# A change to a kernel

A Trainium2 kernel in Tile. Each change is traced through the code before it is run; then its result is given, and at the end why.

## The inputs

From the reference program:

~~~python
D_MODEL = 2048
BATCH = 1
SEQ = 1024
DEPTH = 1
MEM_LEN = 256
EPS = 1e-6
Q_BLOCK = 128
NEG_BIG = 1e9
MLA_HEADS = 8
MLA_NOPE = 128
MLA_ROPE = 64
MLA_V = 128
MLA_Q_RANK = 512
MLA_KV_RANK = 512
ROPE_THETA = 10000.0
NSA_HEADS = 4
NSA_DK = 192
NSA_DV = 128
CMP_LEN = 32
CMP_STRIDE = 16
SLC_LEN = 64
SLC_TOPN = 16
WIN = 512
MEM_HEADS = 4
MEM_DH = 128
MLA_WIDTH = MLA_HEADS * MLA_V
NSA_WIDTH = NSA_HEADS * NSA_DV
MEM_WIDTH = MEM_HEADS * MEM_DH
MIX_WIDTH = MLA_WIDTH + NSA_WIDTH + MEM_WIDTH
IN_SPLITS = (
    MLA_Q_RANK, MLA_KV_RANK, MLA_ROPE, MLA_WIDTH,
    NSA_HEADS * NSA_DK, NSA_DK, NSA_DV, NSA_DK, NSA_DV,
    NSA_DK, NSA_DV, 3 * NSA_HEADS, NSA_WIDTH,
    MEM_WIDTH, MEM_WIDTH,
)
D_IN = sum(IN_SPLITS)
kernel_name = "hybrid_mla_nsa_memory_block"
_drawn_inputs = setup_inputs
def setup_inputs(seed: int = 0) -> dict:
    key = jax.random.key(seed)
    ks = jax.random.split(key, 20)
    def nrm(k, shape, scale):
        return jax.random.normal(k, shape, jnp.float32) * scale
    def gain(k, shape):
        return 1.0 + 0.01 * jax.random.normal(k, shape, jnp.float32)
    return {
        "x": nrm(ks[0], (BATCH, SEQ, D_MODEL), 1.0),
        "mem": nrm(ks[1], (BATCH, MEM_LEN, D_MODEL), 1.0),
        "norm_g": gain(ks[2], (DEPTH, D_MODEL)),
        "w_in": nrm(ks[3], (DEPTH, D_MODEL, D_IN), D_MODEL ** -0.5),
        "q_norm_g": gain(ks[4], (DEPTH, MLA_Q_RANK)),
        "w_uq": nrm(ks[5], (DEPTH, MLA_Q_RANK, MLA_HEADS * (MLA_NOPE + MLA_ROPE)), MLA_Q_RANK ** -0.5),
        "kv_norm_g": gain(ks[6], (DEPTH, MLA_KV_RANK)),
        "w_ukv": nrm(ks[7], (DEPTH, MLA_KV_RANK, MLA_HEADS * (MLA_NOPE + MLA_V)), MLA_KV_RANK ** -0.5),
        "cmp_pe_k": nrm(ks[8], (DEPTH, CMP_LEN, NSA_DK), 0.02),
        "cmp_pe_v": nrm(ks[9], (DEPTH, CMP_LEN, NSA_DV), 0.02),
        "cmp_w1k": nrm(ks[10], (DEPTH, CMP_LEN * NSA_DK, NSA_DK), (CMP_LEN * NSA_DK) ** -0.5),
        "cmp_w2k": nrm(ks[11], (DEPTH, NSA_DK, NSA_DK), NSA_DK ** -0.5),
        "cmp_w1v": nrm(ks[12], (DEPTH, CMP_LEN * NSA_DV, NSA_DV), (CMP_LEN * NSA_DV) ** -0.5),
        "cmp_w2v": nrm(ks[13], (DEPTH, NSA_DV, NSA_DV), NSA_DV ** -0.5),
        "mem_norm_g": gain(ks[14], (DEPTH, D_MODEL)),
        "w_mem_kv": nrm(ks[15], (DEPTH, D_MODEL, 2 * MEM_WIDTH), D_MODEL ** -0.5),
        "w_out": nrm(ks[16], (DEPTH, MIX_WIDTH, D_MODEL), MIX_WIDTH ** -0.5),
        "final_norm_g": gain(ks[17], (D_MODEL,)),
    }
def setup_inputs(seed=0):
    import zlib
    import numpy as np
    out = dict(_drawn_inputs(seed))
    spreads = {}
    factors = {'norm_g': 8.0,
     'q_norm_g': 8.0,
     'kv_norm_g': 8.0,
     'cmp_pe_k': 8.0,
     'cmp_pe_v': 64.0,
     'cmp_w1k': 4.211,
     'cmp_w2k': 4.26,
     'mem_norm_g': 8.0,
     'final_norm_g': 31.896}
    for name, (base, spread) in spreads.items():
        noise = np.random.default_rng([zlib.crc32(name.encode()), seed]).standard_normal(out[name].shape)
        drawn = base * np.exp(spread * noise) if base else spread * noise
        out[name] = __import__('jax').numpy.asarray(drawn.astype(out[name].dtype))
    for name, factor in factors.items():
        out[name] = (out[name] * factor).astype(out[name].dtype)
    return out
~~~

## The kernel

This version passes the check below. Parts that the changes do not touch are left out, as marked.

~~~python
from contextlib import ExitStack
import concourse.bass as bass
from concourse import mybir
from concourse._compat import with_exitstack
F32 = mybir.dt.float32
F32R = mybir.dt.float32r
AF = mybir.ActivationFunctionType
ALU = mybir.AluOpType
AX = mybir.AxisListType
P = 128
SEQ = 1024
DM = 2048
KT = DM // P
NQ = SEQ // P
EPS = 1e-6
BIG = 1e30
QS_MLA = 192.0 ** -0.5
QS_NSA = 192.0 ** -0.5
QS_MEM = 128.0 ** -0.5
SLOPES = [2.0 ** (-2.0 * (h + 1)) for h in range(4)]
KW = 1088
T_CQ = 0
T_CKV = 4
T_KCR = 8
T_KC = 9
T_VC = 10
T_KS = 11
T_KW = 12
T_KSW = 13
T_QM = 14
T_QN = 18
T_QNR = 22
T_ZMLA = 24
T_ZNSA = 32
T_ZMEM = 36
N_TILES = 40
def chunks(w):
    if w <= 512:
        return [(0, w, max(w, 256))]
    f = 384 if w == 640 else 512
    return [(0, f, f), (f, w - f, w - f)]
@with_exitstack
def hybrid_block_kernel(ctx: ExitStack, tc, a, out):
    nc = tc.nc
    V, S, G, PE = nc.vector, nc.scalar, nc.gpsimd, nc.tensor
    cst = ctx.enter_context(tc.tile_pool(name="cst", bufs=1))
    sb = ctx.enter_context(tc.tile_pool(name="sb", bufs=1))
    ps = ctx.enter_context(tc.tile_pool(name="ps", bufs=1, space=bass.MemoryType.PSUM))
    dr = ctx.enter_context(tc.tile_pool(name="dr", bufs=1, space=bass.MemoryType.DRAM))
    uid = [0]
    def nm(s):
        uid[0] += 1
        return f"{s}_{uid[0]}"
    def big(dt=F32R):
        return sb.tile([P, 2048], dt, tag="big", bufs=16, name=nm("big"))
    def whl():
        return (sb.tile([P, KW], F32R, tag="wh", bufs=4, name=nm("wh"))[:, :1024],
                sb.tile([P, KW], F32R, tag="wl", bufs=4, name=nm("wl"))[:, :1024])
    def wraw():
        return sb.tile([P, 1024], F32, tag="wraw", bufs=2, name=nm("wraw"))
    def work(dt=F32):
        return sb.tile([P, 1024], dt, tag="work", bufs=4, name=nm("work"))
    def rs(dt=F32R):
        return sb.tile([P, 1024], dt, tag="rs", bufs=2, name=nm("rs"))
    def small():
        return sb.tile([P, 32], F32, tag="st", bufs=10, name=nm("st"))
    def psS():
        return ps.tile([P, 512], F32, tag="S", bufs=4, name=nm("S"))
    def psT():
        return ps.tile([P, 512], F32, tag="T", bufs=2, name=nm("T"))
    def psO():
        return ps.tile([P, 512], F32, tag="O", bufs=1, name=nm("O"))
    def psJ():
        return ps.tile([P, 512], F32, tag="J", bufs=1, name=nm("J"))
    def load(dst, src):
        nc.sync.dma_start(dst, src)
    def store(dst, src):
        nc.sync.dma_start(dst, src)
    def f(ap):
        return ap.bitcast(F32)
    def lo_of(dst, src, hi, scale=None):
        if scale is None:
            V.tensor_tensor(dst, src, f(hi), op=ALU.subtract)
        else:
            V.scalar_tensor_tensor(dst, src, scale, f(hi), op0=ALU.mult, op1=ALU.subtract)
    def split(hi, lo, src, scale=None):
        if scale is None:
            S.activation(hi, src, AF.Copy)
        else:
            S.activation(hi, src, AF.Copy, scale=scale)
        lo_of(lo, src, hi, scale)
    def mm3(dst, sh, sl, mh, ml, start, stop):
        PE.matmul(dst, sh, mh, start=start, stop=False)
        PE.matmul(dst, sh, ml, start=False, stop=False)
        PE.matmul(dst, sl, mh, start=False, stop=stop)
    def rsqrt(dst, v, s, dim):
        V.tensor_scalar(v, v, 1.0 / dim, EPS, op0=ALU.mult, op1=ALU.add)
        S.activation(s, v, AF.Sqrt)
        V.reciprocal(dst, s)
        V.tensor_tensor(s, v, dst, op=ALU.mult)
        V.tensor_tensor(s, s, dst, op=ALU.mult)
        V.tensor_scalar(s, s, -0.5, 1.5, op0=ALU.mult, op1=ALU.add)
        V.tensor_tensor(dst, dst, s, op=ALU.mult)
    def const(name, shape, dt=F32):
        t = cst.tile(shape, dt, tag=name, name=name)
        load(t, a[name])
        return t
    ng = const("ng", [P, KT])
    def dram(name, shape):
        return dr.tile(shape, F32, name=name)
# ... lines 111 to 117 left out
    qrh = [dram(f"qrh{g}", [P, SEQ]) for g in range(2)]
    qrl = [dram(f"qrl{g}", [P, SEQ]) for g in range(2)]
    ksd = dram("ks", [P, 2048])
    kwd = dram("kw", [P, 2048])
    kswh = dram("kswh", [P, SEQ])
    kswl = dram("kswl", [P, SEQ])
    vsd = dram("vs", [P, 2048])
    vwd = dram("vw", [P, 2048])
    kcd = dram("kc", [P, 256])
    kmd = dram("km", [P, 2048])
    vmd = dram("vm", [P, 2048])
    posd = dram("pos", [64, KW])
    alid = [dram(f"ali{h}", [64, SEQ]) for h in range(4)]
    roped = [dram(f"rope{h}", [64, SEQ]) for h in range(8)]
    zd = [dram(f"z{j}", [P, SEQ]) for j in range(16)]
    ogT = [dram(f"og{j}", [P, SEQ]) for j in range(16)]
    def keep_split(o, dst, n=1024):
        hi, lo = work(F32R), work(F32R)
        split(hi[:, :n], lo[:, :n], o)
        store(dst[0], f(hi[:, :n]))
        store(dst[1], f(lo[:, :n]))
    xt = []
    acc = rs(F32)
    nat = [t[:, :268] for t in (psS(), psS(), psS(), psS(), psT(), psT(), psO(), psJ())]
    for c in range(8):
        wr = wraw()
        load(wr[:, :536], a["w_nat"][c])
        wh, wl = whl()
        split(wh[:, :536], wl[:, :536], wr[:, :536])
        for k in (2 * c, 2 * c + 1):
            xr = work()
            load(xr, a["xT"][k])
            t = big()
            split(t[:, :1024], t[:, 1024:], xr, scale=ng[:, k:k + 1])
            if k == 0:
                S.activation(acc, xr, AF.Square)
            else:
                S.activation(xr, xr, AF.Square)
                G.tensor_tensor(acc, acc, xr, op=ALU.add)
            xt.append(t)
            o = 268 * (k % 2)
            for i in range(NQ):
                mm3(nat[i], t[:, i * P:(i + 1) * P], t[:, 1024 + i * P:1024 + (i + 1) * P],
                    wh[:, o:o + 268], wl[:, o:o + 268], k == 0, k == KT - 1)
    ones = const("ones", [P, P])
    vw = [work(), work(), work()]
    for i in range(NQ):
        d = vw[i // 3][:, (i % 3) * 268:(i % 3) * 268 + 268]
        if i % 2:
            S.activation(d, nat[i], AF.Copy)
        else:
            V.tensor_copy(d, nat[i])
    mg = const("mg", [P, KT])
    R = rs(F32)
    s0 = work()
    Tn = [psT(), psT()]
    rc = psO()
    rcol = cst.tile([P, NQ], F32, name="rcol")
    for n in range(2):
        PE.matmul(Tn[n], ones, acc[:, n * 512:(n + 1) * 512], start=True, stop=True)
    for i in range(NQ):
        PE.matmul(rc[:, 2 * i:2 * i + 2], acc[:, i * P:(i + 1) * P], ones[:, :2], start=True, stop=True)
    rc = rc[:, :16].rearrange("p (i t) -> p i t", t=2)[:, :, 0]
    rsqrt(rcol, rc, small()[:, :NQ], DM)
    for n in range(2):
        h = slice(n * 512, (n + 1) * 512)
        rsqrt(R[:, h], Tn[n], s0[:, h], DM)
    gates = cst.tile([P, NQ, 12], F32, name="gates")
    for n, i0 in enumerate((0, 3, 6)):
        m = min(3, NQ - i0)
        for i in range(i0, i0 + m):
            d = vw[n][:, (i - i0) * 268:(i - i0) * 268 + 268]
            V.tensor_scalar(d, d, rcol[:, i:i + 1], None, op0=ALU.mult)
        v3 = vw[n][:, :m * 268].rearrange("p (i c) -> p i c", c=268)
        S.activation(gates[:, i0:i0 + m, :], v3[:, :, 256:268], AF.Sigmoid)
        hi, lo = whl()
        hi, lo = [t[:, :m * 256].rearrange("p (i c) -> p i c", c=256) for t in (hi, lo)]
        split(hi, lo, v3[:, :, :256])
        for b, dst in enumerate((vsd, vwd)):
            for o, t in ((0, hi), (1024, lo)):
                store(dst[:, o + i0 * P:o + (i0 + m) * P].rearrange("p (i c) -> p i c", c=P), f(t[:, :, b * P:b * P + P]))
    macc = sb.tile([P, 264], F32, tag="z", bufs=2, name="macc")
    kps, vps = [psS() for _ in range(4)], [psJ(), psO()]
    for c in range(4):
        mr = wraw()
        load(mr, a["memT"][c])
        mh, ml = whl()
        for t in range(4):
            k = 4 * c + t
            q = slice(t * 256, t * 256 + 256)
            split(mh[:, q], ml[:, q], mr[:, q], scale=mg[:, k:k + 1])
        S.activation(mr, mr, AF.Square)
        for t in range(4):
            q = slice(t * 256, t * 256 + 256)
            if c == 0 and t == 0:
                G.tensor_copy(macc[:, :256], mr[:, q])
            else:
                G.tensor_tensor(macc[:, :256], macc[:, :256], mr[:, q], op=ALU.add)
        for t in range(4):
            k = 4 * c + t
            wr = wraw()
            load(wr, a["w_mem"][k])
            wh, wl = whl()
            split(wh, wl, wr)
            q = slice(t * 256, t * 256 + 256)
            for h in range(4):
                mm3(kps[h][:, :256], wh[:, h * P:h * P + P], wl[:, h * P:h * P + P],
                    mh[:, q], ml[:, q], k == 0, k == 15)
            for i in range(2):
                o = t * 256 + i * P
                mm3(vps[i], mh[:, o:o + P], ml[:, o:o + P], wh[:, 512:], wl[:, 512:], k == 0, k == 15)
    tm = psT()
    PE.matmul(tm[:, :256], ones, macc[:, :256], start=True, stop=True)
    for i in range(2):
        PE.matmul(tm[:, 256 + 2 * i:258 + 2 * i], macc[:, i * P:(i + 1) * P], ones[:, :2], start=True, stop=True)
    Rm = sb.tile([P, 264], F32, tag="z", bufs=2, name="Rm")
    sw = work()
    rsqrt(Rm[:, :260], tm[:, :260], sw[:, :260], DM)
    t = work()
    for h in range(4):
        q = slice(h * 256, h * 256 + 256)
        V.tensor_tensor(t[:, q], kps[h][:, :256], Rm[:, :256], op=ALU.mult)
    keep_split(t, (kmd[:, :1024], kmd[:, 1024:]))
    t = work()
    for i in range(2):
        V.tensor_scalar(t[:, i * 512:i * 512 + 512], vps[i], Rm[:, 256 + 2 * i:257 + 2 * i], None, op0=ALU.mult)
    keep_split(t, (vmd[:, :1024], vmd[:, 1024:]))
    ident = const("ident", [P, P])
    tri = const("tri", [P, P])
    win = const("win", [P, P])
    cmask = const("cmask", [P, NQ * 64])
    cm01 = const("cm01", [P, 64])
    sel = const("sel", [66, 128])
    qg = const("qg", [P, 4])
    kvg = const("kvg", [P, 4])
    def both(src, dst=None):
        raw = work() if dst is None else dst
        load(raw[:64], src)
        load(raw[64:], src)
        return raw
    def pos_rows():
        t = sb.tile([P, KW], F32R, tag="wh", bufs=4, name=nm("pos"))
        r = wraw()
        for o, n in ((0, 544), (544, 544)):
            load(r[:64, :n], a["posk"][:, o:o + n])
            S.activation(t[:64, o:o + n], r[:64, :n], AF.Copy)
        store(posd, f(t[:64]))
    def ali_rows():
        r = wraw()
        load(r[:64], a["post"])
        for h in range(4):
            t = work(F32R)
            S.activation(t[:64], r[:64], AF.Copy, scale=SLOPES[h])
            store(alid[h], f(t[:64]))
    pes = sb.tile([P, 96], F32, tag="pe", bufs=1, name="pes")
    load(pes, a["pes"])
    hid = sb.tile([P, 264], F32, tag="z", bufs=2, name="hid")
    cmp_ = {}
    def deint(o, key, pe):
        hi = sb.tile([P, KW], F32R, tag="wh", bufs=4, name=nm("dh"))
        lo = sb.tile([P, KW], F32R, tag="wl", bufs=4, name=nm("dl"))
        dh = hi[:, :1056].rearrange("p (l c) -> p l c", c=66)
        dl = lo[:, :1056].rearrange("p (l c) -> p l c", c=66)
        split(dh[:, :, :64], dl[:, :, :64], o.rearrange("p (c l) -> p l c", l=16))
        split(dh[:, :, 64:66], dl[:, :, 64:66], pe.rearrange("p (a l) -> p l a", a=2))
        cmp_[key] = (dh, dl)
    def kc_start():
        raw = work()
        load(raw, cmp_["kc"])
        deint(raw, "k", pes[:, :32])
        cmp_["Yk"] = psJ()
    def kc_rest():
        raw = both(kcrd[:64])
        t = sb.tile([P, KW], F32R, tag="wh", bufs=4, name=nm("dr"))
        rh = t[:, :528].rearrange("p (m c) -> p m c", c=66)
        rl = t[:, 528:1056].rearrange("p (m c) -> p m c", c=66)
        src = raw.rearrange("p (c m t) -> p t m c", m=8, t=2)
        psrc = pes[:, 32:64].rearrange("p (a m t) -> p t m a", a=2, t=2)
        for t in range(2):
            q = slice(64 * t, 64 * t + 64)
            split(rh[q, :, :64], rl[q, :, :64], src[q, t])
            split(rh[q, :, 64:66], rl[q, :, 64:66], psrc[q, t])
        cmp_["r"] = (rh, rl)
    def kc_chunk(c):
        wr = wraw()
        load(wr[:, :768], a["w1k"][c])
        wh, wl = whl()
        split(wh[:, :768], wl[:, :768], wr[:, :768])
        for t in range(2):
            k = 2 * c + t
            sh, sl = cmp_["k"] if k < 16 else cmp_["r"]
            mm3(cmp_["Yk"][:66, :384], sh[:, k % 16, :], sl[:, k % 16, :], wh[:, t * 384:t * 384 + 384],
                wl[:, t * 384:t * 384 + 384], k == 0, k == 23)
    def pre(y, o, n, width):
        t_ = psO()
        for t in range(2):
            PE.matmul(t_[:n, :64], y[:66, t * width + o:t * width + o + n], sel[:, t * 64:t * 64 + 64],
                      start=t == 0, stop=t == 1)
        return t_[:n, :64]
    def kc_mid():
        yk = work()
        S.activation(yk[:66, :384], cmp_["Yk"][:66, :384], AF.Copy)
        S.activation(hid[:, :64], pre(yk, 0, 128, 192), AF.Silu)
        S.activation(hid[:64, 64:128], pre(yk, 128, 64, 192), AF.Silu)
    def kc_end():
        w2 = work()
        load(w2[:, :512], a["w2"][:, :512])
        o = work(F32R)
        t3 = psO()
        PE.matmul(t3[:, :64], w2[:, :128], hid[:, :64], start=True, stop=False)
        PE.matmul(t3[:, :64], w2[:64, 256:384], hid[:64, 64:128], start=False, stop=True)
        split(o[:, :64], o[:, 64:128], t3[:, :64])
        t4 = psO()
        PE.matmul(t4[:, :64], w2[:, 128:256], hid[:, :64], start=True, stop=False)
        PE.matmul(t4[:, :64], w2[:64, 384:512], hid[:64, 64:128], start=False, stop=True)
        split(o[:, 128:192], o[:, 192:256], t4[:, :64])
        store(kcd, f(o[:, :256]))
    def vc_start():
        raw = work()
        load(raw, cmp_["vc"])
        deint(raw, "v", pes[:, 64:96])
        cmp_["Yv"] = psJ()
    def vc_chunk(c):
        wr = wraw()
        load(wr, a["w1v"][c])
        wh, wl = whl()
        split(wh, wl, wr)
        dh, dl = cmp_["v"]
        for t in range(4):
            k = 4 * c + t
            mm3(cmp_["Yv"][:66, :256], dh[:, k, :], dl[:, k, :], wh[:, t * 256:t * 256 + 256],
                wl[:, t * 256:t * 256 + 256], k == 0, k == 15)
    def vc_mid():
        yv = work()
        S.activation(yv[:66, :256], cmp_["Yv"][:66, :256], AF.Copy)
        S.activation(hid[:, 128:192], pre(yv, 0, 128, 128), AF.Silu)
    vcm = cst.tile([P, 2, 128], F32R, name="vcm")
    def vc_end():
        w2 = work()
        load(w2[:, :128], a["w2"][:, 512:])
        t5 = psO()
        PE.matmul(t5[:64, :128], hid[:, 128:192], w2[:, :128], start=True, stop=True)
        G.memset(f(vcm), 0.0)
        split(vcm[:64, 0], vcm[:64, 1], t5[:64, :128])
    cacc = {}
    def c_sum(j):
        g = j // 4
        t = work()
        load(t, cd[j])
        if j % 4 == 0:
            cacc[g] = rs(F32)
            S.activation(cacc[g], t, AF.Square)
        else:
            S.activation(t, t, AF.Square)
            G.tensor_tensor(cacc[g], cacc[g], t, op=ALU.add)
    def c_norm(g):
        r = work()
        s0 = work()
        for n in range(2):
            h = slice(n * 512, (n + 1) * 512)
            t = psT()
            PE.matmul(t, ones, cacc[g][:, h], start=True, stop=True)
            rsqrt(r[:, h], t, s0[:, h], 512)
        store(rd[g], r)
    def c_scale(j):
        r, t = work(), work()
        load(r, rd[j // 4])
        load(t, cd[j])
        V.scalar_tensor_tensor(t, t, (qg if j < 4 else kvg)[:, j % 4:j % 4 + 1], r, op0=ALU.mult, op1=ALU.mult)
        keep_split(t, (cs_d[j][:, :1024], cs_d[j][:, 1024:]))
    def k_rope():
        ka, kb_, t = work(), work(), work()
        x1, x2 = kcrd[64:96], kcrd[96:128]
        for g in range(4):
            load(ka[32 * g:32 * g + 32], x1 if g % 2 == 0 else x2)
            load(kb_[32 * g:32 * g + 32], x2 if g % 2 == 0 else x1)
        load(t, a["kcos"])
        V.tensor_tensor(ka, ka, t, op=ALU.mult)
        t = work()
        load(t, a["ksin"])
        G.tensor_tensor(kb_, kb_, t, op=ALU.mult)
        V.tensor_tensor(ka, ka, kb_, op=ALU.add)
        keep_split(ka, (kped[:, :1024], kped[:, 1024:]))
    def flush(oj, p, O):
        z = sb.tile([P, 264], F32, tag="z", bufs=2, name=nm("z"))[:, :256]
        load(z, zd[oj][:, p * 256:p * 256 + 256])
        og = sb.tile([P, 256], F32, tag="og", bufs=2, name=nm("og"))
        V.tensor_tensor(og, O, z, op=ALU.mult)
        store(ogT[oj][:, p * 256:p * 256 + 256], og)
    def expo(dst, src, m, s):
        S.activation(dst, src, AF.Exp, bias=m, scale=-1.0, accum_out=s)
    def scale_p(p, fcol):
        G.tensor_scalar(p, p, fcol, 1.0, op0=ALU.mult, op1=ALU.mult)
    mem = {}
    def mem_start(h):
        qh, ql = whl()
        load(f(qh), qmd[h][:, :1024])
        load(f(ql), qmd[h][:, 1024:])
        kv = rs()
        load(f(kv[:, :512]).rearrange("p (t c) -> p t c", t=2), kmd.rearrange("p (t x) -> p t x", t=2)[:, :, h * 256:h * 256 + 256])
        for o in range(2):
            load(f(kv[:, 512 + 256 * o:768 + 256 * o]).rearrange("p (k c) -> p k c", k=2),
                 vmd.rearrange("p (t k x) -> p t k x", t=2, k=2)[:, o, :, h * P:h * P + P])
        mem[h] = (qh, ql, kv)
    def mem_pair(h, p):
        qh, ql, kv = mem[h]
        A = psJ()
        for t in range(2):
            c = (2 * p + t) * P
            mm3(A[:, t * 256:t * 256 + 256], qh[:, c:c + P], ql[:, c:c + P], kv[:, :256], kv[:, 256:512], True, True)
        st = small()
        V.tensor_reduce(st[:, 0:2], A.rearrange("p (t c) -> p t c", t=2), axis=AX.X, op=ALU.min)
        Pt = work()
        for t in range(2):
# ... lines 432 to 435 left out
        T = psT()
        for t in range(2):
            for kt in range(2):
                o = kt * 256 + t * P
                PE.transpose(T[:, o:o + P], Pt[:, t * 256 + kt * P:t * 256 + kt * P + P], ident)
        hl = work(F32R)
        split(hl[:, :512], hl[:, 512:], T)
        O = psO()
        for kt in range(2):
            q = slice(kt * 256, kt * 256 + 256)
            mm3(O[:, :256], kv[:, 512 + kt * P:512 + kt * P + P], kv[:, 768 + kt * P:768 + kt * P + P],
                hl[:, q], hl[:, 512 + kt * 256:768 + kt * 256], kt == 0, kt == 1)
        flush(12 + h, p, O[:, :256])
    def wtile(j, half):
        wr = wraw()
        load(wr, a["w_feat"][j][:, half * 1024:(half + 1) * 1024])
        wh, wl = whl()
        split(wh, wl, wr)
        return wh.rearrange("p (k m) -> p k m", k=8), wl.rearrange("p (k m) -> p k m", k=8)
    def proj_k(A, w, k):
        wh, wl = w
        kk = k % 8
        for sw, off, first, last in ((wh, 0, True, False), (wh, 1024, False, False), (wl, 0, False, True)):
            for n in range(2):
                PE.matmul(A[n], sw[:, kk, :], xt[k][:, off + n * 512:off + (n + 1) * 512],
                          start=(k == 0 and first), stop=(k == KT - 1 and last))
    def evac(j, A):
        o = work()
        for n in range(2):
            h = slice(n * 512, (n + 1) * 512)
            if T_QN <= j < T_ZMLA:
                V.scalar_tensor_tensor(o[:, h], A[n], -QS_NSA, R[:, h], op0=ALU.mult, op1=ALU.mult)
            elif T_QM <= j < T_QN:
                V.scalar_tensor_tensor(o[:, h], A[n], -QS_MEM, R[:, h], op0=ALU.mult, op1=ALU.mult)
            else:
                V.tensor_tensor(o[:, h], A[n], R[:, h], op=ALU.mult)
        if j >= T_ZMLA:
            S.activation(o, o, AF.Silu)
            store(zd[j - T_ZMLA], o)
        elif j < 8:
            store(cd[j], o)
        elif j == T_KCR:
            store(kcrd, o)
        elif j in (T_KC, T_VC):
            key = "kc" if j == T_KC else "vc"
            cmp_[key] = dram(key + "raw", [P, SEQ])
            store(cmp_[key], o)
        elif j in (T_KSW, T_QNR, T_QNR + 1):
            hi, lo = (kswh, kswl) if j == T_KSW else (qrh[j - T_QNR], qrl[j - T_QNR])
            keep_split(o, (hi, lo))
        else:
            d = ksd if j == T_KS else kwd if j == T_KW else qnd[j - T_QN] if j >= T_QN else qmd[j - T_QM]
# ... lines 488 to 492 left out
    def at(pos, *fs):
        side.setdefault(pos, []).extend(fs)
# ... lines 495 to 501 left out
        at(5, lambda c=c: kc_chunk(c))
# ... lines 503 to 520 left out
    for n, j in enumerate(order[:-2]):
        A = [psS(), psS()]
# ... lines 523 to 531 left out
    ws = [wtile(j, half) for half in range(2) for j in js]
    for k in range(KT):
        for n in range(2):
            proj_k(As[n], ws[(k // 8) * 2 + n], k)
    for n in range(2):
        evac(js[n], As[n])
    kh_ = [sb.tile([P, KW], F32R, tag="wh", bufs=4, name=nm("ks")) for _ in range(2)]
    kl_ = [sb.tile([P, KW], F32R, tag="wl", bufs=4, name=nm("ks")) for _ in range(2)]
# ... lines 540 to 560 left out
    vs, vw_ = big(), big()
    load(f(vs), vsd)
    load(f(vw_), vwd)
    def scores(d, qm, q1, q2, km, k1, k2, c, k0, n):
        PE.matmul(d, qm[0][:, c:c + P], km[0][:, k0:k0 + n], start=True, stop=False)
        PE.matmul(d, qm[0][:, c:c + P], km[1][:, k0:k0 + n], start=False, stop=False)
        PE.matmul(d, qm[1][:, c:c + P], km[0][:, k0:k0 + n], start=False, stop=False)
        PE.matmul(d, q1[:, c:c + P], k1[:, k0:k0 + n], start=False, stop=False)
        PE.matmul(d, q2[:, c:c + P], k2[:, k0:k0 + n], start=False, stop=True)
    def low(r, n, diag, wmask, m, tmp):
        lo, hi = (P if wmask else 0), (n - P if diag else n)
        init = 3e38
        if hi > lo:
            d = tmp if diag or wmask else m
            V.tensor_reduce(d, r[:, lo:hi], axis=AX.X, op=ALU.min)
            init = d
        if wmask:
            d = tmp if diag else m
            V.tensor_tensor_reduce(r[:, :P], r[:, :P], win, scale=1.0, scalar=init, op0=ALU.add, op1=ALU.min, accum_out=d)
            init = d
        if diag:
            V.tensor_tensor_reduce(r[:, hi:n], r[:, hi:n], tri, scale=1.0, scalar=init, op0=ALU.add, op1=ALU.min, accum_out=m)
    def merge(m, s, e, tot, M, tmp):
        V.tensor_tensor(M, m[:, 0:1], m[:, 1:2], op=ALU.min)
        S.activation(e, m, AF.Exp, bias=M, scale=-1.0)
        V.tensor_tensor(tmp, s, e, op=ALU.mult)
        V.tensor_scalar(tot, tmp[:, 0:1], tmp[:, 1:2], 1e-20, op0=ALU.add, op1=ALU.add)
    def transposes(blocks, pts, half):
        i = 0
        while i < len(blocks):
            s0 = blocks[i][0]
            n = 1
            while i + n < len(blocks) and blocks[i + n][0] == s0 + n and (s0 + n) // 4 == s0 // 4:
                n += 1
            T = psT()
            for t in range(n):
                PE.transpose(T[:, t * P:t * P + P], blocks[i + t][1], ident)
            hi, lo = pts[s0 // 4]
            o = s0 % 4
            src = T[:, :n * P].rearrange("p (b c) -> p b c", c=P)
            dh = hi.rearrange("p (b c) -> p b c", c=256)[:, o:o + n, half * P:half * P + P]
            dl = lo.rearrange("p (b c) -> p b c", c=256)[:, o:o + n, half * P:half * P + P]
            split(dh, dl, src)
            i += n
    def zero_block(pts, slot, half):
        for t in pts[slot // 4]:
            o = (slot % 4) * 256 + half * P
            G.memset(f(t[:, o:o + P]), 0.0)
    def nsa_q(h):
        q = big()
        load(f(q), qnd[h])
        qr = big()
        q1, q2 = qr[:, :1024], qr[:, 1024:]
        g, r0 = h // 2, 64 * (h % 2)
        load(f(q1[:64]), qrh[g][r0:r0 + 64])
        load(f(q1[64:]), qrl[g][r0:r0 + 64])
        load(f(q2[:64]), qrh[g][r0:r0 + 64])
        load(f(q2[64:]), alid[h])
        return (q[:, :1024], q[:, 1024:]), q1, q2
    def nsa_tile(h, q, i, pts, p, ns, w0, nw):
        qm, q1, q2 = q
        half = i % 2
        c = i * P
        st = small()
        P1, P2 = work(), work()
        wS = (i + 1) * P
        if i == 7:
            cs = [(0, 512, 512), (512, 512, 512)]
            cp = (None, 0, 64)
        else:
            n0 = {0: 192, 1: 320, 2: 448, 3: 320}.get(i, 448)
# ... lines 632 to 637 left out
        if i == 7:
            A = psS()
            scores(A[:, :64], qm, q1, q2, ksm, ks1, ks2, c, 0, 64)
            C = A[:, :64]
        sl = []
        for n, (k0, w, wc) in enumerate(cs):
            A = psS()
            if n == 0 and i < 7:
                scores(A[:, :max(256, w + 64)], qm, q1, q2, ksm, ks1, ks2, c, 0, max(256, w + 64))
                C = A[:, :64]
# ... lines 648 to 654 left out
        for k0, w, wc in chunks(wW):
            A = psS()
            scores(A[:, :wc], qm, q1, q2, kwm, kw1, kw2, c, kb * P + k0, wc)
            wn.append((A[:, :w], k0, w))
        tmp = st[:, 25:27]
        V.tensor_tensor_reduce(C, C, cmask[:, i * 64:i * 64 + 64], scale=1.0, scalar=3e38, op0=ALU.add, op1=ALU.min,
                               accum_out=st[:, 0:1])
        for b, (br, Pt, wm) in enumerate(((sl, P1, False), (wn, P2, i >= 4))):
            mc, sc = 1 + 2 * b, 6 + 2 * b
            for n, (r, k0, w) in enumerate(br):
                low(r, w, n == len(br) - 1, wm and n == 0, st[:, mc + n:mc + n + 1], st[:, 27 + b:28 + b])
                expo(Pt[:, k0:k0 + w], r, st[:, mc + n:mc + n + 1], st[:, sc + n:sc + n + 1])
            if b == 0:
                expo(P2[:, 640:704], C, st[:, 0:1], st[:, 5:6])
                G.memset(P2[:, 704:768], 0.0)
                if i == 0:
                    V.tensor_tensor(P2[:, 640:704], P2[:, 640:704], cm01, op=ALU.mult)
                    V.tensor_reduce(st[:, 5:6], P2[:, 640:704], axis=AX.X, op=ALU.add)
                V.tensor_scalar(st[:, 17:18], st[:, 5:6], 1e-20, None, op0=ALU.add)
            if len(br) == 2:
                merge(st[:, mc:mc + 2], st[:, sc:sc + 2], st[:, 13 + 2 * b:15 + 2 * b], st[:, 18 + b:19 + b],
                      st[:, 11 + b:12 + b], tmp)
            else:
                V.tensor_scalar(st[:, 18 + b:19 + b], st[:, sc:sc + 1], 1e-20, None, op0=ALU.add)
        fr = st[:, 20:23]
        V.reciprocal(fr, st[:, 17:20])
        V.tensor_tensor(fr, fr, gates[:, i, 3 * h:3 * h + 3], op=ALU.mult)
        for b, (br, Pt) in enumerate(((sl, P1), (wn, P2))):
            if len(br) == 2:
                e = st[:, 13 + 2 * b:15 + 2 * b]
                V.tensor_scalar(e, e, fr[:, 1 + b:2 + b], None, op0=ALU.mult)
                fs = [e[:, 0:1], e[:, 1:2]]
            else:
                fs = [fr[:, 1 + b:2 + b]]
            for n, (r, k0, w) in enumerate(br):
                scale_p(Pt[:, k0:k0 + w], fs[n])
        scale_p(P2[:, 640:704], fr[:, 0:1])
# ... lines 692 to 701 left out
    for h in range(4):
        q = qn
        for p in range(4):
# ... lines 705 to 716 left out
            O = psO()
            for s in range(nslot):
# ... lines 719 to 725 left out
                o = (s % 4) * 256
                hi, lo = pts[s // 4]
                mm3(O[:, :256], vh, vl, hi[:, o:o + 256], lo[:, o:o + 256], s == 0, s == nslot - 1)
            flush(8 + h, p, O[:, :256])
    def latent(j0):
        ts_ = []
        for k in range(4):
            t = big()
            load(f(t), cs_d[j0 + k])
            ts_.append(t)
        return ts_
    cq = latent(0)
    def latw(src):
        wr = wraw()
        load(wr, src)
        wh, wl = whl()
        split(wh, wl, wr)
        return wh, wl
    ct, sn = rs(F32), rs(F32)
    load(ct, a["qcos"])
    load(sn, a["qsin"])
    for g in range(2):
        wh, wl = latw(a["w_uqr"][g])
        o1, o2, u1, u2 = work(), work(), work(), work()
        for n in range(2):
            h = slice(n * 512, (n + 1) * 512)
            As = [psS(), psS()]
            for t in range(2):
                for k in range(4):
                    o = t * 512 + k * P
                    mm3(As[t], wh[:, o:o + P], wl[:, o:o + P], cq[k][:, h], cq[k][:, 1024 + n * 512:1536 + n * 512],
                        k == 0, k == 3)
            V.tensor_tensor(o1[:, h], As[0], ct[:, h], op=ALU.mult)
            V.tensor_tensor(o2[:, h], As[0], sn[:, h], op=ALU.mult)
            V.tensor_tensor(u1[:, h], As[1], sn[:, h], op=ALU.mult)
            V.tensor_tensor(u2[:, h], As[1], ct[:, h], op=ALU.mult)
            G.tensor_tensor(o1[:, h], o1[:, h], u1[:, h], op=ALU.subtract)
            G.tensor_tensor(o2[:, h], o2[:, h], u2[:, h], op=ALU.add)
        for hh in range(4):
            store(roped[4 * g + hh][:32], o1[32 * hh:32 * hh + 32])
            store(roped[4 * g + hh][32:], o2[32 * hh:32 * hh + 32])
    ckv = latent(4)
    kr = big()
# ... lines 769 to 772 left out
    def lat_pieces(h, prev):
        d = Head()
        pieces = []
        if h % 2 == 0:
            d.vv = (big(), big())
            vw = []
            def vpiece(i2):
                if not vw:
                    vw.extend(latw(a["w_uv"][h // 2]))
                wh, wl = vw
                J = psJ()
                for t in range(2):
                    i = 2 * i2 + t
                    for k in range(4):
                        mm3(J[:, t * 256:t * 256 + 256], ckv[k][:, i * P:(i + 1) * P], ckv[k][:, 1024 + i * P:1024 + (i + 1) * P],
                            wh[:, k * 256:k * 256 + 256], wl[:, k * 256:k * 256 + 256], k == 0, k == 3)
                split(d.vv[0][:, i2 * 512:i2 * 512 + 512], d.vv[1][:, i2 * 512:i2 * 512 + 512], J)
            pieces += [lambda i2=i2: vpiece(i2) for i2 in range(4)]
        else:
            d.vv = prev.vv
        qk = []
        def qkpiece(s, n):
            if not qk:
# ... lines 796 to 799 left out
                raw = both(roped[h])
                d.q1 = rs()
                S.activation(d.q1, raw, AF.Copy)
                lo_of(d.q1[64:], raw[64:], d.q1[64:])
            wh, wl = qk
            src, dst, scale = ((cq, d.qm, -QS_MLA), (ckv, d.km, None))[s]
            J = psJ()
            for k in range(4):
                o = s * 512 + k * P
                mm3(J, wh[:, o:o + P], wl[:, o:o + P],
                    src[k][:, n * 512:(n + 1) * 512], src[k][:, 1024 + n * 512:1024 + (n + 1) * 512], k == 0, k == 3)
            split(dst[0][:, n * 512:(n + 1) * 512], dst[1][:, n * 512:(n + 1) * 512], J, scale=scale)
        pieces += [lambda s=s, n=n: qkpiece(s, n) for s in range(2) for n in range(2)]
        return d, pieces
    def mla_tile(d, i, pts):
        half = i % 2
        st = small()
        Pt = work()
        cs = []
        for k0, w, wc in chunks((i + 1) * P):
            A = psS()
            scores(A[:, :wc], d.qm, d.q1, d.q1, d.km, kr1, kr2, i * P, k0, wc)
            cs.append((A[:, :w], k0, w))
        for n, (r, k0, w) in enumerate(cs):
            low(r, w, n == len(cs) - 1, False, st[:, n:n + 1], st[:, 8:9])
            expo(Pt[:, k0:k0 + w], r, st[:, n:n + 1], st[:, 2 + n:3 + n])
        if len(cs) == 2:
            e = st[:, 4:6]
            merge(st[:, 0:2], st[:, 2:4], e, st[:, 6:7], st[:, 9:10], st[:, 10:12])
            V.reciprocal(st[:, 7:8], st[:, 6:7])
            V.tensor_scalar(e, e, st[:, 7:8], None, op0=ALU.mult)
        else:
            V.tensor_scalar(st[:, 6:7], st[:, 2:3], 1e-20, None, op0=ALU.add)
            V.reciprocal(st[:, 4:5], st[:, 6:7])
        for n, (r, k0, w) in enumerate(cs):
            scale_p(Pt[:, k0:k0 + w], st[:, 4 + n:5 + n])
        if half == 0:
            zero_block(pts, i + 1, 0)
        transposes([(j, Pt[:, j * P:j * P + P]) for j in range(i + 1)], pts, half)
    d, pieces = lat_pieces(0, None)
    for x in pieces:
        x()
    for h in range(8):
        nd, pieces = lat_pieces(h + 1, d) if h < 7 else (None, [])
        for p in range(4):
            for x in pieces[len(pieces) * p // 4:len(pieces) * (p + 1) // 4]:
                x()
            ns = 2 * p + 2
            pts = [whl() for _ in range((ns + 3) // 4)]
            for half in range(2):
                mla_tile(d, 2 * p + half, pts)
            O = psO()
            for s in range(ns):
                o = (s % 4) * 256
                vo = s * 256 + (h % 2) * P
                hi, lo = pts[s // 4]
                mm3(O[:, :256], d.vv[0][:, vo:vo + P], d.vv[1][:, vo:vo + P], hi[:, o:o + 256], lo[:, o:o + 256],
                    s == 0, s == ns - 1)
            flush(h, p, O[:, :256])
# ... lines 859 to 862 left out
    def finish(y, st, row):
        V.tensor_reduce(st[:, 4:5], st[:, 0:4], axis=AX.X, op=ALU.add)
        rsqrt(st[:, 5:6], st[:, 4:5], st[:, 6:7], DM)
        for n in range(2):
            h = slice(n * 1024, (n + 1) * 1024)
            V.scalar_tensor_tensor(y[:, h], y[:, h], st[:, 5:6], gf[:, h], op0=ALU.mult, op1=ALU.mult)
            store(out[row * P:(row + 1) * P, h], y[:, h])
    for g in range(2):
        ogs = []
        for k2 in range(8):
# ... lines 873 to 875 left out
            t = big()
            split(t[:, :1024], t[:, 1024:], raw)
            ogs.append(t)
        ys = [big(F32) for _ in range(4)]
        sts = [small() for _ in range(4)]
        for i in range(4):
            load(ys[i], a["x"][(4 * g + i) * P:(4 * g + i + 1) * P, :])
        def add_x(i, n, ps_):
            y = ys[i][:, n * 512:(n + 1) * 512]
            V.tensor_tensor(y, ps_, y, op=ALU.add)
            sq = work()
            S.activation(sq[:, :512], y, AF.Square, accum_out=sts[i][:, n:n + 1])
        def omm(ps_, c, i, wh, wl):
            for t in range(2):
                o = t * 512 + i * P
                mm3(ps_, ogs[c][:, o:o + P], ogs[c][:, 1024 + o:1024 + o + P],
                    wh[:, t * 512:t * 512 + 512], wl[:, t * 512:t * 512 + 512], 2 * c + t == 0, 2 * c + t == 15)
        for n in range(4):
            accs = [psS() for _ in range(4)] if n % 2 == 0 else [psT(), psT(), psO(), psJ()]
            last = g == 1 and n == 3
            ws = []
            for c in range(8):
# ... lines 898 to 902 left out
                elif last and c == 3:
                    wh, wl = rs(), rs()
                else:
                    wh, wl = whl()
                split(wh, wl, wr)
                ws.append((wh, wl))
                if not last:
# ... lines 910 to 918 left out
def _prep(inp):
    import numpy as np
    c = np.ascontiguousarray
    A = {k: np.asarray(v) for k, v in inp.items()}
    x = A["x"][0]
    w = A["w_in"][0]
    off = np.cumsum([0, 512, 512, 64, 1024, 768, 192, 128, 192, 128, 192, 128, 12, 512, 512, 512])
    cq, ckv, kro, zm, qn, kc, vc, ks, vs, kw, vw, gn, zn, qm, zme = [np.arange(off[i], off[i + 1]) for i in range(15)]
    t = []
    t += [cq[i * 128:i * 128 + 128] for i in range(4)]
# ... lines 929 to 937 left out
    def tiles(w3, cols):
        return c(w3[:, :, cols].transpose(1, 0, 2)).reshape(128, -1)
    r = {}
    r["w_feat"] = np.stack([tiles(w3, f) for f in t])
    wn = w3[:, :, np.concatenate([vs, vw, gn])]
    r["w_nat"] = c(wn.reshape(8, 2, 128, 268).transpose(0, 2, 1, 3)).reshape(8, 128, 536)
    r["xT"] = c(x.T).reshape(16, 128, 1024)
    r["x"] = c(x)
    r["memT"] = c(A["mem"][0].T.reshape(4, 4, 128, 256).transpose(0, 2, 1, 3)).reshape(4, 128, 1024)
    col = lambda g: c(g.reshape(-1, 128).T)
    r["ng"], r["mg"], r["qg"], r["kvg"] = col(A["norm_g"][0]), col(A["mem_norm_g"][0]), col(A["q_norm_g"][0]), col(A["kv_norm_g"][0])
    r["fg"] = c(np.broadcast_to(A["final_norm_g"][None, :], (128, 2048)))
    wm = A["w_mem_kv"][0].reshape(16, 128, 1024)
    r["w_mem"] = c(wm)
# ... lines 952 to 978 left out
    f32 = np.float32
    r["ident"] = np.eye(128, dtype=f32)
    r["ones"] = np.ones((128, 128), f32)
    r["tri"] = np.where(i[None, :] > i[:, None], f32(BIG), f32(0)).astype(f32)
# ... lines 983 to 989 left out
    s0 = ((ch[:, None] == n[None, :]) | (ch[:, None] == 64)) & (n < 63)[None, :]
# ... lines 991 to 1005 left out
def kernel(**inputs):
# ... lines 1007 to 1012 left out
    aps = {k[3:]: nc.dram_tensor(k, v.shape, _mybir.dt.from_np(v.dtype), kind="ExternalInput").ap() for k, v in arrays.items()}
    out = nc.dram_tensor("out", (1024, 2048), F32, kind="ExternalOutput").ap()
# ... lines 1015 to 1019 left out
~~~

## The check

Each version is built for the chip and then run in the instruction-level simulator with its race detector on. The run must end, and the outputs must be finite and agree with the reference within bounds. A version can fail by a data race, a semaphore race, a deadlock, NaN or inf, wrong values, a read of memory that it has not written, or a refusal by the build. The simulator fills memory that was never written with NaN and refuses most reads of bytes that still belong to an earlier tile. Tile gives a tile its slot at its first write; tiles of one tag take their slots in the order in which the code first writes them, while other ready work may be reordered; a deadlock over slots is found when the kernel is built.

## Change 1, to the kernel above

~~~diff
--- before.py
+++ after.py
@@ -160,6 +160,7 @@
                 mm3(nat[i], t[:, i * P:(i + 1) * P], t[:, 1024 + i * P:1024 + (i + 1) * P],
                     wh[:, o:o + 268], wl[:, o:o + 268], k == 0, k == KT - 1)
     ones = const("ones", [P, P])
+    mg = const("mg", [P, KT])
     vw = [work(), work(), work()]
     for i in range(NQ):
         d = vw[i // 3][:, (i % 3) * 268:(i % 3) * 268 + 268]
@@ -167,35 +168,6 @@
             S.activation(d, nat[i], AF.Copy)
         else:
             V.tensor_copy(d, nat[i])
-    mg = const("mg", [P, KT])
-    R = rs(F32)
-    s0 = work()
-    Tn = [psT(), psT()]
-    rc = psO()
-    rcol = cst.tile([P, NQ], F32, name="rcol")
-    for n in range(2):
-        PE.matmul(Tn[n], ones, acc[:, n * 512:(n + 1) * 512], start=True, stop=True)
-    for i in range(NQ):
-        PE.matmul(rc[:, 2 * i:2 * i + 2], acc[:, i * P:(i + 1) * P], ones[:, :2], start=True, stop=True)
-    rc = rc[:, :16].rearrange("p (i t) -> p i t", t=2)[:, :, 0]
-    rsqrt(rcol, rc, small()[:, :NQ], DM)
-    for n in range(2):
-        h = slice(n * 512, (n + 1) * 512)
-        rsqrt(R[:, h], Tn[n], s0[:, h], DM)
-    gates = cst.tile([P, NQ, 12], F32, name="gates")
-    for n, i0 in enumerate((0, 3, 6)):
-        m = min(3, NQ - i0)
-        for i in range(i0, i0 + m):
-            d = vw[n][:, (i - i0) * 268:(i - i0) * 268 + 268]
-            V.tensor_scalar(d, d, rcol[:, i:i + 1], None, op0=ALU.mult)
-        v3 = vw[n][:, :m * 268].rearrange("p (i c) -> p i c", c=268)
-        S.activation(gates[:, i0:i0 + m, :], v3[:, :, 256:268], AF.Sigmoid)
-        hi, lo = whl()
-        hi, lo = [t[:, :m * 256].rearrange("p (i c) -> p i c", c=256) for t in (hi, lo)]
-        split(hi, lo, v3[:, :, :256])
-        for b, dst in enumerate((vsd, vwd)):
-            for o, t in ((0, hi), (1024, lo)):
-                store(dst[:, o + i0 * P:o + (i0 + m) * P].rearrange("p (i c) -> p i c", c=P), f(t[:, :, b * P:b * P + P]))
     macc = sb.tile([P, 264], F32, tag="z", bufs=2, name="macc")
     kps, vps = [psS() for _ in range(4)], [psJ(), psO()]
     for c in range(4):
@@ -226,13 +198,44 @@
             for i in range(2):
                 o = t * 256 + i * P
                 mm3(vps[i], mh[:, o:o + P], ml[:, o:o + P], wh[:, 512:], wl[:, 512:], k == 0, k == 15)
-    tm = psT()
-    PE.matmul(tm[:, :256], ones, macc[:, :256], start=True, stop=True)
-    for i in range(2):
-        PE.matmul(tm[:, 256 + 2 * i:258 + 2 * i], macc[:, i * P:(i + 1) * P], ones[:, :2], start=True, stop=True)
+    ident = const("ident", [P, P])
+    def col_rsqrt(col, sq, n, dim):
+        t = psT()
+        for i in range(n):
+            PE.matmul(t[:, 2 * i:2 * i + 2], sq[:, i * P:(i + 1) * P], ones[:, :2], start=True, stop=True)
+        rsqrt(col, t[:, :2 * n].rearrange("p (i t) -> p i t", t=2)[:, :, 0], small()[:, :n], dim)
+    def spread(dst, col, n):
+        dg = work()
+        for i in range(n):
+            V.tensor_scalar(dg[:, i * P:(i + 1) * P], ident, col[:, i:i + 1], None, op0=ALU.mult)
+        for i0 in range(0, n, 4):
+            t = psT()
+            m = min(4, n - i0)
+            for i in range(i0, i0 + m):
+                PE.matmul(t[:, (i - i0) * P:(i - i0 + 1) * P], ones, dg[:, i * P:(i + 1) * P], start=True, stop=True)
+            S.activation(dst[:, i0 * P:(i0 + m) * P], t[:, :m * P], AF.Copy)
+    rcol = cst.tile([P, NQ], F32, name="rcol")
+    col_rsqrt(rcol, acc, NQ, DM)
+    R = rs(F32)
+    spread(R, rcol, NQ)
+    gates = cst.tile([P, NQ, 12], F32, name="gates")
+    for n, i0 in enumerate((0, 3, 6)):
+        m = min(3, NQ - i0)
+        for i in range(i0, i0 + m):
+            d = vw[n][:, (i - i0) * 268:(i - i0) * 268 + 268]
+            V.tensor_scalar(d, d, rcol[:, i:i + 1], None, op0=ALU.mult)
+        v3 = vw[n][:, :m * 268].rearrange("p (i c) -> p i c", c=268)
+        S.activation(gates[:, i0:i0 + m, :], v3[:, :, 256:268], AF.Sigmoid)
+        hi, lo = whl()
+        hi, lo = [t[:, :m * 256].rearrange("p (i c) -> p i c", c=256) for t in (hi, lo)]
+        split(hi, lo, v3[:, :, :256])
+        for b, dst in enumerate((vsd, vwd)):
+            for o, t in ((0, hi), (1024, lo)):
+                store(dst[:, o + i0 * P:o + (i0 + m) * P].rearrange("p (i c) -> p i c", c=P), f(t[:, :, b * P:b * P + P]))
     Rm = sb.tile([P, 264], F32, tag="z", bufs=2, name="Rm")
-    sw = work()
-    rsqrt(Rm[:, :260], tm[:, :260], sw[:, :260], DM)
+    rmc = small()
+    col_rsqrt(rmc[:, :2], macc, 2, DM)
+    spread(Rm, rmc, 2)
     t = work()
     for h in range(4):
         q = slice(h * 256, h * 256 + 256)
@@ -240,9 +243,8 @@
     keep_split(t, (kmd[:, :1024], kmd[:, 1024:]))
     t = work()
     for i in range(2):
-        V.tensor_scalar(t[:, i * 512:i * 512 + 512], vps[i], Rm[:, 256 + 2 * i:257 + 2 * i], None, op0=ALU.mult)
+        V.tensor_scalar(t[:, i * 512:i * 512 + 512], vps[i], rmc[:, i:i + 1], None, op0=ALU.mult)
     keep_split(t, (vmd[:, :1024], vmd[:, 1024:]))
-    ident = const("ident", [P, P])
     tri = const("tri", [P, P])
     win = const("win", [P, P])
     cmask = const("cmask", [P, NQ * 64])
@@ -371,13 +373,10 @@
             S.activation(t, t, AF.Square)
             G.tensor_tensor(cacc[g], cacc[g], t, op=ALU.add)
     def c_norm(g):
+        col = small()
+        col_rsqrt(col[:, :NQ], cacc[g], NQ, 512)
         r = work()
-        s0 = work()
-        for n in range(2):
-            h = slice(n * 512, (n + 1) * 512)
-            t = psT()
-            PE.matmul(t, ones, cacc[g][:, h], start=True, stop=True)
-            rsqrt(r[:, h], t, s0[:, h], 512)
+        spread(r, col, NQ)
         store(rd[g], r)
     def c_scale(j):
         r, t = work(), work()
~~~

### Trace

1. The hunks, in order.
 - Hunk 1: `mg = const("mg", [P, KT])` moves above the evacuation of `nat`. It has its own tag in pool `cst`.
 - Hunk 2: the block computing `R`, `rcol`, `gates`, `vsd` and `vwd` leaves its place before the `memT` loop. `s0`, `Tn` and the old `rc` (tags work, T, O) go.
 - Hunk 3: after the `memT` loop, `ident` is loaded, `col_rsqrt` and `spread` are defined, and the block returns using them. `tm` and `sw` go. `rmc` (tag st) is added, and `Rm` (tag z) is filled by `spread`.
 - Hunk 4: the `vps` scale reads `rmc[:, i:i+1]` instead of `Rm[:, 256 + 2 * i:257 + 2 * i]`. The old `ident` line goes.
 - Hunk 5: `c_norm` uses both helpers. It takes one st column and one work tile `dg` in place of `s0`.

2. Constants. `mg` is read by `split(..., scale=mg[:, k:k + 1])` in the `memT` loop, still after its load. `ident` is first read in `spread`, after the new load. Later readers (`PE.transpose`) use the same name, and no second `const("ident"...)` remains. Pool `cst` holds the same tiles as before, so no space changes there.

3. Does `col_rsqrt` compute the right number? With `acc` as stationary operand, `PE.matmul(t[:, 2 * i:2 * i + 2], sq[:, i * P:(i + 1) * P], ones[:, :2])` gives out[m, 0:2] = the sum over k of acc[k, 128i + m]. This is the sum of squares for token 128i + m.
 - For n = 8, trip 0 writes columns 0:2, trip 4 writes 8:10 and trip 7 writes 14:16.
 - The view `t[:, :16]` rearranged with t=2 and index 0 reads columns 0, 2, ..., 14, a [128, 8] operand. All are written.
 - For n = 2 the view covers columns 0 and 2 of four written columns.

4. Does `start=True` on eight matmuls in one bank destroy earlier columns? The Trainium skill's PSUM page says that a first matmul clears the has_written bits of the bank, not the data. Each column pair is one complete group, with nothing added later, so the earlier results stay.

5. `rsqrt` on this view: `V.tensor_scalar(v, v, 1.0 / dim, EPS, ...)` writes fp32 back to PSUM, a 4-byte dtype. `S.activation(s, v, AF.Sqrt)` reads it into `small()[:, :n]`, and `V.tensor_tensor(s, v, dst, op=ALU.mult)` has one PSUM input and one SBUF input. That is within the limit of one PSUM tensor input per VectorE instruction. The shapes are [128, n] throughout: `rcol` is [P, 8], `rmc[:, :2]` is [P, 2] and `col[:, :NQ]` is [P, 8].

6. `spread` arithmetic. `dg[k, i*P + j]` is `ident[k, j] * col[k, i]`, so it is col[j, i] at k = j and zero elsewhere. `PE.matmul(..., ones, dg[...])` sums over k with ones, so every output partition holds col[j, i] at column j.
 - With n = 8: i0 = 0 gives m = 4, i from 0 to 3, output columns 0:512, copied to `dst[:, 0:512]`. i0 = 4 writes bank columns 0:512 again in a fresh tile, copied to `dst[:, 512:1024]`.
 - With n = 2: m = 2, 256 columns, copied to `Rm[:, 0:256]`.
 - Column 128i + j of `R` is thus the value for that token in every partition, as the removed ones-matmul plus `rsqrt` produced.
 - Each product is a value times one plus zeros, so the sum adds no cancellation. Both operands are F32, like the removed `PE.matmul(Tn[n], ones, acc...)`, and the 512 fp32 columns fill one bank.

7. Is any unwritten element read? `dg` is written for n*128 columns, and only those are streamed. For n = 2, `dg[:, 256:]` is never read. `Rm[:, 256:260]` is no longer written; its readers are `Rm[:, :256]` in the `kps` loop, and the `vps` line that used the tail now reads `rmc`. For i = 0 and 1, `rmc[:, i:i+1]` is token 128i + p, matching the rows of `vps[i]`, whose stationary slice is `mh[:, o:o + P]` with o = t*256 + i*P.

8. Tag work, 4 slots. `vw` takes three at its copies and now holds them through the `memT` loop. Could a work tile in that loop be starved? The loop calls `wraw()` and `whl()` only. After it, the `dg` of `spread(R, ...)` takes the fourth slot. The gates loop then reads and frees `vw[0]`, `vw[1]` and `vw[2]`; it needs no work tile. The `dg` for `Rm`, `t` and the two tiles of `keep_split` come afterwards, and each waits only on earlier work. No cycle arises.

9. Tag rs, 2 slots: `acc` takes the first, live across the `memT` loop, and `R` the second. The first write of `R` comes in `spread` after `acc` has been consumed. `cacc[0]` later reuses the slot of `acc`, as its final read is in `col_rsqrt`. Nothing in the `memT` loop requests rs.

10. PSUM tags. `nat` used S four times, T twice, O and J once. `kps` takes S, and `vps` takes J and O, each after the `nat` copies.
 - The removed `rc = psO()` used to sit between; without it `vps[1]` simply follows `nat[6]`.
 - After the loop only T is requested: one tile in `col_rsqrt`, two in `spread(R)`, one and one for the memory norm.
 - Two T slots rotate, each tile being freed by its `rsqrt` or `S.activation` read. `kps` and `vps` stay live meanwhile, in S, J and O, which the helpers never request. All eight banks stay accounted for.

11. Tags wh, wl, z and st. `memT` keeps one pair `mh`, `ml` plus one pair per t, of four. The gates loop takes three more pairs in turn, each freed by its stores. In z, `macc` and `Rm` are the two, and `hid` follows when `macc` is done. In st, `rmc` and a scratch column are two of ten. The scratch gets its first write (`S.activation(s, ...)`) before the `V.reciprocal(dst, s)` that first writes the column, so allocation follows the code order.

12. `c_norm`: `cacc[g]` is F32 [128, 1024], so eight stationary slices fit. `dim` is 512, matching four tiles of 128 features. Are the work slots enough? `dg` and `r` make two, the same number as the removed `r` and `s0`. `dg` is written first; `r` is first written by the copy of the first T tile. `store(rd[g], r)` comes after both copies fill 0:1024. The left-out lines that place `c_norm` among the side work are not touched by the diff.

13. Moved readers. `R` is next read in `evac`, and `gates` in `nsa_tile`, both after the new block. `vsd` and `vwd` are loaded much later by `load(f(vs), vsd)` and `load(f(vw_), vwd)`. The block still scales `vw` by `rcol[:, i:i + 1]` before the Sigmoid and `split`, for m = 3, 3, 2. The removed tiles `tm`, `sw` and `Tn` have no remaining printed reader. Tile derives every wait from these accesses, and no semaphore is handwritten here.

14. Weighing. No step ended in a fault. The riskiest new access is the broadcast through `dg` and T into `R`, `Rm` and `r`, and it is closed by `V.tensor_scalar(dg[:, i * P:(i + 1) * P], ident, col[:, i:i + 1], ...)`, which puts the right token on the right column. The next is the long hold on three work slots, closed by the `memT` loop requesting none. The forecast is that the version passes, with the left-out side schedule as the remaining doubt.

Verdict before the run: it passes the check (chance of passing: 88 in 100).

### Result

The version passed the check.

## Why change 1 passed

A near version deadlocked:

~~~text
DeadlockException: Deadlock detected!
Tile O_135_1183 (needed by I-1184, InstMatmult from kernel.py::205) is waiting for a slot of tag 'O' of pool 'ps' (bufs=1); all of that tag's slots are held by O_74_727.
Tile wraw_169_1432 (needed by I-1433, InstDMACopy from kernel.py::76) is waiting for a slot of tag 'wraw' of pool 'sb' (bufs=2); all of that tag's slots are held by wraw_160_1318, wraw_163_1372.
If the tiles on a line above must be live at the same time, raise bufs= for their tag or give some of them another tag.
  line 1014, in kernel: with _tile.TileContext(nc) as tc:
~~~

From that version to this one:

~~~diff
--- before.py
+++ after.py
@@ -201,5 +201,5 @@
     ident = const("ident", [P, P])
     def col_rsqrt(col, sq, n, dim):
-        t = psO()
+        t = psT()
         for i in range(n):
             PE.matmul(t[:, 2 * i:2 * i + 2], sq[:, i * P:(i + 1) * P], ones[:, :2], start=True, stop=True)
~~~

The easiest place to break was the accumulator tile inside `col_rsqrt`. When it is first called, `vps` still holds its results in `[psJ(), psO()]`. These tags have `bufs=1`, and the last read of `vps` is the later line `V.tensor_scalar(t[:, i * 512:i * 512 + 512], vps[i], rmc[:, i:i+1], ...)`. That line needs `rmc`, which `col_rsqrt(rmc[:, :2], macc, 2, DM)` produces. A tile of tag O or J requested in the helper would therefore wait on a read that waits on the helper.

`t = psT()` avoids this. Tag T has two slots, `nat[4]` and `nat[5]` have been copied out, and each helper tile is freed by its own `rsqrt` or `S.activation`.

The near version differs only in `t = psO()`. Its message says `O_135_1183`, needed by a matmul, waits on tag 'O' (`bufs=1`), held by `O_74_727`. Its line 205 is the `PE.matmul` inside `col_rsqrt`, four lines below the `ident` line at 201, so the waiter is the helper's `t`. Counting the printed `nm` calls makes number 135 the `t` of the first call and number 74 `vps[1]`. The `wraw` line is likely a knock-on. The rule, a slot is not reused while a later reader needs it, comes from the message and the stated slot rule.

The trace in hindsight. The forecast was right. Step 10 decided it: "`kps` and `vps` stay live meanwhile, in S, J and O, which the helpers never request". Checked against `col_rsqrt` and `spread`, both request PSUM only through `psT()`, so that holds.

Step 1 is false on hunk 5: "It takes one st column". `c_norm` takes two st tiles, `col = small()` and the `small()[:, :n]` inside `col_rsqrt`; with ten slots this changes nothing.

The pass settles the doubt of step 12, which rested on the left-out lines that place `c_norm` among the side work. Step 14 ranked the broadcast values as riskiest; the near run shows the tag of the helper's tile was the tighter point. On a chip: not run.

To carry over. When a computation moves below a point where PSUM results wait for it, check that the helper's PSUM tag is not a single-slot tag held by a tile whose last reader needs the helper's result.
